# A change to a kernel

A Trainium2 kernel in raw Bass. Each change is traced through the code before it is run; then its result is given, and at the end why.

## The inputs

From the reference program:

~~~python
D_MODEL = 1024
BATCH = 1
SEQ = 4096
DEPTH = 2
N_MIXERS = 2
N_SSM_LAYERS = (DEPTH + 1) // 2
N_CONV_LAYERS = DEPTH // 2
SSM_WIDTH = D_MODEL
SSM_GROUP = 16
SSM_GROUPS = SSM_WIDTH // SSM_GROUP
SSM_STATE = 64
SSM_CHUNK = 128
DT_MIN = 0.001
DT_MAX = 0.1
CONV_WIDTH = D_MODEL
CONV_K = 3
N_GROUPS = 4
EXPERTS_PER_GROUP = 8
N_EXPERTS = N_GROUPS * EXPERTS_PER_GROUP
TOP_K = 2
D_EXPERT = D_MODEL // 2
RMS_EPS = 1e-6
kernel_name = 'hybrid_s5_shortconv_hier_moe'
_drawn_inputs = setup_inputs
def setup_inputs(seed: int = 0) -> dict:
    f32 = jnp.float32
    key = jax.random.key(seed)
    ks = jax.random.split(key, 32)
    def nrm(k, shape, scale):
        return jax.random.normal(k, shape, f32) * scale
    n_idx = jnp.arange(SSM_STATE, dtype=f32)
    ssm_shape = (N_SSM_LAYERS, SSM_GROUPS, SSM_STATE)
    return {
        'x': nrm(ks[0], (BATCH, SEQ, D_MODEL), 1.0),
        'c': nrm(ks[1], (BATCH, D_MODEL), 1.0),
        'ada_w': nrm(ks[2], (DEPTH, D_MODEL, 6 * D_MODEL), 0.1 * D_MODEL ** -0.5),
        'ada_b': nrm(ks[3], (DEPTH, 6 * D_MODEL), 0.02),
        'norm1_g': 1.0 + nrm(ks[4], (DEPTH, D_MODEL), 0.02),
        'norm2_g': 1.0 + nrm(ks[5], (DEPTH, D_MODEL), 0.02),
        'ssm_w_in': nrm(ks[6], (N_SSM_LAYERS, D_MODEL, SSM_WIDTH), D_MODEL ** -0.5),
        'ssm_lam_re': -0.5 + nrm(ks[7], ssm_shape, 0.01),
        'ssm_lam_im': math.pi * n_idx + nrm(ks[8], ssm_shape, 0.01),
        'ssm_log_dt': jax.random.uniform(ks[9], (N_SSM_LAYERS, SSM_GROUPS), f32,
                                         math.log(DT_MIN), math.log(DT_MAX)),
        'ssm_b_re': nrm(ks[10], (N_SSM_LAYERS, SSM_GROUPS, SSM_STATE, SSM_GROUP), (2 * SSM_GROUP) ** -0.5),
        'ssm_b_im': nrm(ks[11], (N_SSM_LAYERS, SSM_GROUPS, SSM_STATE, SSM_GROUP), (2 * SSM_GROUP) ** -0.5),
        'ssm_c_re': nrm(ks[12], (N_SSM_LAYERS, SSM_GROUPS, SSM_GROUP, SSM_STATE), SSM_STATE ** -0.5),
        'ssm_c_im': nrm(ks[13], (N_SSM_LAYERS, SSM_GROUPS, SSM_GROUP, SSM_STATE), SSM_STATE ** -0.5),
        'ssm_d': nrm(ks[14], (N_SSM_LAYERS, SSM_WIDTH), 1.0),
        'ssm_w_glu': nrm(ks[15], (N_SSM_LAYERS, SSM_WIDTH, 2 * D_MODEL), SSM_WIDTH ** -0.5),
        'conv_w_in': nrm(ks[16], (N_CONV_LAYERS, D_MODEL, 3 * CONV_WIDTH), D_MODEL ** -0.5),
        'conv_w': nrm(ks[17], (N_CONV_LAYERS, CONV_K, CONV_WIDTH), CONV_K ** -0.5),
        'conv_w_out': nrm(ks[18], (N_CONV_LAYERS, CONV_WIDTH, D_MODEL), CONV_WIDTH ** -0.5),
        'moe_wg': nrm(ks[19], (DEPTH, D_MODEL, N_GROUPS), D_MODEL ** -0.5),
        'moe_bg': nrm(ks[20], (DEPTH, N_GROUPS), 0.01),
        'moe_we': nrm(ks[21], (DEPTH, D_MODEL, N_EXPERTS), D_MODEL ** -0.5),
        'moe_be': nrm(ks[22], (DEPTH, N_EXPERTS), 0.01),
        'moe_w1': nrm(ks[23], (DEPTH, N_EXPERTS, D_MODEL, D_EXPERT), D_MODEL ** -0.5),
        'moe_w3': nrm(ks[24], (DEPTH, N_EXPERTS, D_MODEL, D_EXPERT), D_MODEL ** -0.5),
        'moe_w2': nrm(ks[25], (DEPTH, N_EXPERTS, D_EXPERT, D_MODEL), D_EXPERT ** -0.5),
        'final_g': 1.0 + nrm(ks[26], (D_MODEL,), 0.02),
    }
def setup_inputs(seed=0):
    import zlib
    import numpy as np
    out = dict(_drawn_inputs(seed))
    spreads = {}
    factors = {}
    for name, (base, spread) in spreads.items():
        noise = np.random.default_rng([zlib.crc32(name.encode()), seed]).standard_normal(out[name].shape)
        drawn = base * np.exp(spread * noise) if base else spread * noise
        out[name] = __import__('jax').numpy.asarray(drawn.astype(out[name].dtype))
    for name, factor in factors.items():
        out[name] = (out[name] * factor).astype(out[name].dtype)
    return out
~~~

## The kernel

This version passes the check below. Parts that the changes do not touch are left out, as marked.

~~~python
from contextlib import ExitStack
import numpy as np
import concourse.bass as bass
from concourse import mybir
F32 = mybir.dt.float32
F32R = mybir.dt.float32r
I32 = mybir.dt.int32
ALU = mybir.AluOpType
ACT = mybir.ActivationFunctionType
AX = mybir.AxisListType
P = 128
D = 1024
KD = D // P
T = 4096
NT = T // P
HALF = 512
L = T // P
G, S, CH = 64, 64, 16
# ... lines 19 to 21 left out
NG, EG, NE = 4, 8, 32
FE = 512
KF = FE // P
TILES = 2 * T // P + NE - 1
SLOTS = (TILES + 1) * P
EPS = 1e-6
MOD = 6 * D
SH1, SC1, G1, SH2, SC2, G2 = range(6)
class Chain:
    def __init__(self, eng, sem, base=0):
        self.eng, self.sem, self.base, self.n = eng, sem, base, 0
    def __call__(self, ins):
        self.n += 1
        ins.then_inc(self.sem, 1)
        self.eng.wait_ge(self.sem, self.base + self.n)
def at(i, s, d=0):
    return i + (s + d) // 2, (s + d) % 2
def pairs(eng, n, body):
    body(0, True, False)
    with eng.Fori(1, n - 1) as i:
        body(i, False, False)
    body(n - 1, False, True)
class Core:
    def __init__(self, nc, ctx):
        self.nc, self.ctx = nc, ctx
    def sem(self, name, n=None):
        if n is None:
            return self.nc.alloc_semaphore(name)
        return [self.nc.alloc_semaphore(f"{name}{i}") for i in range(n)]
    def phase(self, build, *args, **kw):
        with self.nc.cleanup_on_exit():
            build(self, *args, **kw)
    def sb(self, ctx, name, shape, dt=F32):
        return ctx.enter_context(self.nc.sbuf_tensor(name, shape, dt))
    def sbs(self, ctx, name, n, shape, dt=F32):
        return [self.sb(ctx, f"{name}{i}", shape, dt) for i in range(n)]
    def raw_low(self, ctx, name, shape):
        at_byte = -(-self.nc.sbuf_base // 32) * 32
        raw = self.sb(ctx, name + "_raw", shape)
        return raw, self.nc.alloc_sbuf_tensor_at(name + "_lo", shape, F32R, offset=at_byte)
    def ps(self, ctx, name, shape):
        return ctx.enter_context(self.nc.psum_tensor(name, shape, F32))
def product(pe, out, lhs, rhs, start, stop):
    (lh, ll), (rh, rl) = lhs, rhs
    pe.matmul(out, lh, rl, start=start, stop=False)
    pe.matmul(out, ll, rh, start=False, stop=False)
    return pe.matmul(out, lh, rh, start=False, stop=stop)
def row(ap, a, n):
    return ap[:, a:a + n].broadcast_to([P, n])
def constants(core, ident):
    nc = core.nc
    step = core.sem("ident_step")
    with nc.Block() as block:
        @block.gpsimd
        def _(pool):
            c = Chain(pool, step)
            c(pool.memset(ident[:], 0.0))
            c(pool.affine_select(out=ident[:], in_=ident[:], compare_op=ALU.not_equal, fill=1.0,
                                 base=0, pattern=[[-1, P]], channel_multiplier=1))
# ... lines 81 to 83 left out
    c_ld, b_ld, w_ld = core.sem("c_loaded"), core.sem("ada_b_loaded"), core.sem("ada_w_loaded", 2)
# ... lines 85 to 91 left out
        mod = core.sb(ctx, "mod_row", [1, 2, MOD])
        ps = [core.ps(ctx, f"mod_ps{l}", [P, HALF]) for l in range(2)]
        block = ctx.enter_context(nc.Block())
# ... lines 95 to 107 left out
        def _(act):
            act.wait_ge(c_ld, 16)
            act.activation(cond[:, 1, :], cond[:, 0, :], ACT.Silu).then_inc(cond_ready, 1)
# ... lines 111 to 144 left out
    const_ld, w_ld, x_ld = core.sem("a_const_loaded"), core.sem("a_w_loaded"), core.sem("a_x_loaded", 2)
    w_hi_ready, w_ready = core.sem("a_w_hi_ready"), core.sem("a_w_split")
    step, var, std = core.sem("a_dve_step"), core.sem("a_var_ready", 2), core.sem("a_std_ready", 2)
# ... lines 148 to 153 left out
        gain, shift = core.sb(ctx, "a_gain", [P, D]), core.sb(ctx, "a_shift", [P, D])
        scale = core.sb(ctx, "a_scale", [P, D])
        w_raw, w_lo = core.raw_low(ctx, "a_w", [P, KD, D])
        w_hi = core.sb(ctx, "a_w_hi", [P, KD, D], F32R)
        xb = core.sbs(ctx, "a_x", 2, [P, D])
        hn = core.sbs(ctx, "a_hn", 2, [P, D])
# ... lines 160 to 166 left out
        block = ctx.enter_context(nc.Block())
# ... lines 168 to 180 left out
        def _(pool):
            pool.sem_inc(stage_free, 1)
            with pool.Fori(0, NT // BLK) as n:
                pool.wait_ge(blk_ready, BLK * n + BLK)
                pool.dma_start(u_view[bass.ds(n, 1)].squeeze(0), stage[:]).then_inc(blk_stored, 16)
                pool.wait_ge(blk_stored, 16 * n + 16)
                pool.sem_inc(stage_free, 1)
# ... lines 188 to 217 left out
            def body(i, first, last):
                for s in range(2):
                    if not (last and s == 1):
                        low(*at(i, s, 1))
                    if not last:
                        norm(*at(i, s, 2))
# ... lines 224 to 246 left out
            def body(i, first, last):
                for s in range(2):
                    if not (last and s == 1):
                        transposes(*at(i, s, 1))
                    products(i, s)
# ... lines 252 to 282 left out
            def body(i, first, last):
                for s in range(2):
                    if not (last and s == 1):
                        high(*at(i, s, 1))
                    if not last:
                        std_of(*at(i, s, 2))
                    evacuate(i, s)
            pairs(act, NT // 2, body)
def ssm_tables(core, ident, lam_re, lam_im, log_dt, b_re, b_im, c_re, c_im, d_skip, tab):
# ... lines 292 to 296 left out
    step, pre, tp, done = core.sem("t_dve_step"), core.sem("t_rows_ready"), core.sem("t_transposed"), core.sem("t_done")
    to_act, to_dve = core.sem("t_for_act"), core.sem("t_from_act")
    sw = core.sem("t_swap_step")
    with ExitStack() as ctx:
# ... lines 301 to 304 left out
        X, Y = core.sb(ctx, "t_bx", [P, G, CH]), core.sb(ctx, "t_by", [P, G, CH])
        tmp, tmp2 = core.sb(ctx, "t_tmp", [P, G, CH]), core.sb(ctx, "t_tmp2", [P, G, CH])
        ab = core.sb(ctx, "t_ab", [P, 14, G])
# ... lines 308 to 311 left out
        block = ctx.enter_context(nc.Block())
# ... lines 313 to 331 left out
        def _(pool):
            c = Chain(pool, sw)
            c(pool.memset(tab.swap[:], 0.0))
            for off in (-S, S):
                c(pool.affine_select(out=tab.swap[:], in_=tab.swap[:], compare_op=ALU.not_equal, fill=1.0,
                                     base=off, pattern=[[-1, P]], channel_multiplier=1))
        @block.tensor
        def _(pe):
            pe.wait_ge(ld, loads)
            pe.transpose(ps_l[:].rearrange("p a g -> p (a g)"), lam[:].rearrange("p a s -> p (a s)"), ident[:])
            pe.wait_ge(pre, 1)
            for n in range(2):
                for a in range(8):
                    last = pe.transpose(ps_c[n][:, a, :], crow[:, n, a, :, :].rearrange("p h s -> p (h s)"), ident[:])
            last.then_inc(tp, 1)
# ... lines 347 to 447 left out
    tabs, zeroed = core.sem("s_tables", 2), core.sem("s_zeroed")
# ... lines 449 to 464 left out
        R = [core.sbs(ctx, f"s_r{b}_", BG, [P, L, CH]) for b in range(2)]
# ... lines 466 to 473 left out
        block = ctx.enter_context(nc.Block())
# ... lines 475 to 564 left out
            def body(i, first, last):
                for s in range(2):
                    if not (last and s == 1):
                        ii, ss = at(i, s, 1)
                        dve.wait_ge(batch_done, 2 * ii + ss)
                        prepare(ii, ss)
# ... lines 571 to 700 left out
def project(core, ident, tag, layer, glu, src, w, x_view, norm_g, wg, bg, we, be, mod_dram, x1_dram, hn_dram, logits):
    nc = core.nc
    sem = lambda name, n=None: core.sem(f"{tag}_{name}", n)
    NB_ = (4 if glu else 2)
    const_ld, w_ld, s_ld, x_ld = sem("const_loaded"), sem("w_loaded", KD), sem("src_loaded", 2), sem("x_loaded", 2)
    w_hi_ready, w_split, step = sem("w_hi"), sem("w_split"), sem("dve_step")
# ... lines 707 to 710 left out
    ht_psum, ht_out, lg_psum, lg_out = sem("hT_in_psum"), sem("hT_out"), sem("logits_in_psum"), sem("logits_out")
    with ExitStack() as ctx:
        sb = lambda name, shape, dt=F32: core.sb(ctx, f"{tag}_{name}", shape, dt)
        sbs = lambda name, n, shape, dt=F32: core.sbs(ctx, f"{tag}_{name}", n, shape, dt)
# ... lines 715 to 717 left out
        gate1, gain, shift = sb("gate1", [P, D]), sb("gain", [P, D]), sb("shift", [P, D])
        wr, br = sb("router", [P, KD, NL]), sb("router_bias", [P, NL])
        srcb = sbs("src", 2, [P, KD, P])
        xb, hn = sbs("x", 2, [P, D]), sbs("hn", 2, [P, D])
        h_hi, h_lo = sbs("sT_hi", 2, [P, KD, P], F32R), sbs("sT_lo", 2, [P, KD, P], F32R)
        acc = sb("acc", [P, 2, HALF])
        hT = sb("hT", [P, KD, P])
# ... lines 725 to 727 left out
        pH = core.ps(ctx, f"{tag}_pH", [P, KD, P])
        accf = acc[:].rearrange("p a b -> p (a b)")
        block = ctx.enter_context(nc.Block())
# ... lines 731 to 776 left out
        def _(dve):
            dve.wait_ge(const_ld, 8 * 16)
            base = 2
# ... lines 780 to 822 left out
            def body(i, first, last):
                for s in range(2):
                    if not (last and s == 1):
                        low(*at(i, s, 1))
                    if not first:
                        out_logits(*at(i, s, -2))
                    finish(i, s)
# ... lines 830 to 833 left out
        def _(act):
# ... lines 835 to 868 left out
            def body(i, first, last):
# ... lines 870 to 880 left out
        def _(pe):
            pe.sem_inc(ht_psum, 1)
            pe.sem_inc(out_read, 1)
            def turned(i, s):
                pe.wait_ge(s_ld[s], 16 * i + 16)
                pe.wait_ge(tlo[(s + 1) % 2], i + 1 + (0 if s == 0 else 1))
                for k in range(KD):
                    last = pe.transpose(pT[:, k, :], srcb[s][:, k, :], ident[:])
                last.then_inc(tp[s], 1)
# ... lines 890 to 899 left out
            def turned_hn(i, s):
# ... lines 901 to 906 left out
                last.then_inc(ht_psum, 1)
            def router(i, s):
                n = 2 * i + s
                pe.wait_ge(ht_out, n + 2)
# ... lines 911 to 916 left out
            def body(i, first, last):
                for s in range(2):
# ... lines 919 to 923 left out
                    if not (first and s == 0):
                        turned_hn(*at(i, s, -1))
            pairs(pe, NT // 2, body)
# ... lines 927 to 943 stand in the diff
        m1, m2, gp = sb("m1", [P, NT, 1]), sb("m2", [P, NT, 1]), sb("gp", [P, NT, 1])
# ... lines 945 to 947 left out
        OH = [sb(f"oh{k}", [P, NT, NE]) for k in range(2)]
# ... lines 949 to 955 stand in the diff
        block = ctx.enter_context(nc.Block())
        flat = lambda a: a.rearrange("p a b -> p (a b)")
        @block.gpsimd
        def _(pool):
            c = Chain(pool, istep)
            c(pool.memset(ones[:], 1.0))
# ... lines 962 to 968 stand in the diff
            pool.wait_ge(zero_st, 16)
# ... lines 970 to 976 left out
        def _(act):
            act.wait_ge(to_act, 1)
            act.activation(g4[:], g4[:], ACT.Exp).then_inc(to_dve, 1)
            act.wait_ge(to_act, 2)
            act.activation(a3[:], a3[:], ACT.Exp).then_inc(to_dve, 1)
        @block.tensor
        def _(pe):
            pe.wait_ge(mask_ready, 1)
            for lhs, out in ((upper, pr), (ones, pc)):
                for h in range(2):
# ... lines 987 to 999 stand in the diff
            tt, ts, red, copy = dve.tensor_tensor, dve.tensor_scalar, dve.tensor_reduce, dve.tensor_copy
            bc = lambda a, n: a.broadcast_to([P, NT, n])
            def first_of(values, best, n, out):
                t_ = tmp[:, :, 0:n]
                c(tt(t_, values, bc(best, n), ALU.is_equal))
# ... lines 1005 to 1013 stand in the diff
            dve.sem_inc(to_act, 1)
# ... lines 1015 to 1060 left out
            while h < NE:
                c(copy(y[:, 0:h], x[:, 0:h]))
# ... lines 1063 to 1074 stand in the diff
            c(tt(V[:], V[:], x[:].unsqueeze(1).broadcast_to([P, NT, NE]), ALU.add))
            for k in range(2):
                c(tt(OH[k][:], OH[k][:], V[:], ALU.mult))
# ... lines 1078 to 1235 stand in the diff
        junk = sb("junk", [P, D])
        eps = sb("eps", [P, 1])
        stat = sbs("stat", 2, [P, 4])
        hT = sbs("hT", 2, [P, KD, P])
        pT = [core.ps(ctx, f"{tag}_pT{s}", [P, KD, P]) for s in range(2)]
        block = ctx.enter_context(nc.Block())
# ... lines 1242 to 1249 left out
        def _(sp):
            def load(i, s):
                sp.dma_start(xb[s][:], tile_of(x1_view, i, s)).then_inc(x_ld[s], 16)
            def store(i, s):
                sp.wait_ge(hn_ready[s], i + 1)
                if last_layer:
                    sp.dma_start(tile_of(out_view, i, s), hn[s][:]).then_inc(x_st[s], 16)
                else:
# ... lines 1258 to 1264 stand in the diff
                load_mod(sp, mod_dram, layer + 1, SH1, shift[:], const_ld)
            load(0, 0)
# ... lines 1267 to 1279 left out
        def _(pool):
            with pool.Fori(0, NT // 2) as i:
                for s in range(2):
                    n = 2 * i + s
                    pool.wait_ge(summed, n + 1)
                    for k in range(2):
                        pool.tensor_copy(ix[s][k][:], pos[:, bass.ds(n, 1), k]).then_inc(ix_ready, 1)
                    pool.wait_ge(ix_ready, 2 * n + 2)
                    pool.sem_inc(gath, 1)
                    for k in range(2):
                        pool.indirect_dma_start(og[s][k][:], None, o_dram,
                                                bass.IndirectOffsetOnAxis(ap=ix[s][k][:, 0:1], axis=0)) \
                            .then_inc(o_ld[s], 16)
        @block.scalar
        def _(act):
# ... lines 1295 to 1304 stand in the diff
                act.activation(junk[:], xb[s][:], ACT.Square, accum_out=stat[s][:, 0:1]).then_inc(squares, 1)
                act.wait_ge(squares, n + 1)
                act.activation(stat[s][:, 1:2], stat[s][:, 0:1], ACT.Sqrt, scale=1.0 / D, bias=eps[:, 0:1]) \
                   .then_inc(std, 1)
            def out_t(i, s):
                act.wait_ge(tp, 2 * i + s + 3)
                if not (isinstance(i, int) and i == 0):
# ... lines 1312 to 1322 stand in the diff
            pairs(act, NT // 2, body)
            if not last_layer:
                out_t(NT // 2 - 1, 1)
        if not last_layer:
            @block.tensor
            def _(pe):
                pe.sem_inc(tp, 2)
                with pe.Fori(0, NT // 2) as i:
                    for s in range(2):
                        pe.wait_ge(hn_ready[s], i + 1)
                        pe.wait_ge(t_out[s], i + 1)
                        for k in range(KD):
                            last = pe.transpose(pT[s][:, k, :], hn[s][:, k * P:(k + 1) * P], ident[:])
                        last.then_inc(tp, 1)
# ... lines 1337 to 1363 stand in the diff
                        dve.wait_ge(x_st[s], 16 * i)
                else:
# ... lines 1366 to 1370 left out
                else:
                    c(stt(out=hn[s][:], in0=xb[s][:], scalar=stat[s][:, 2:3], in1=gain[:],
                          op0=ALU.mult, op1=ALU.mult))
                    tt(hn[s][:], hn[s][:], shift[:], ALU.add).then_inc(hn_ready[s], 1)
            lastcall = [False]
            add(0, 0)
            def body(i, first, last):
                for s in range(2):
                    if last and s == 1:
                        lastcall[0] = True
                    else:
                        add(*at(i, s, 1))
                    norm(i, s)
            pairs(dve, NT // 2, body)
def conv_in(core, tag, w_in, conv_w, hnT_dram, z_dram):
    nc = core.nc
    NC_, MC = 4, 2
    W = P * MC
    TB = T // HALF
    sem = lambda name, n=None: core.sem(f"{tag}_{name}", n)
    w_ld, w_hi_r, w_split, cw_ld = sem("w_loaded", 2), sem("w_hi"), sem("w_split"), sem("taps_loaded")
    r_ld, r_hi, r_lo = sem("r_loaded", 2), sem("r_hi"), sem("r_split")
    mm, c_out, used, step = sem("bank"), sem("c_out"), sem("banks_read"), sem("dve_step")
    z_ready, z_go, z_st = sem("z_ready"), sem("z_stores"), sem("z_stored", 2)
    with ExitStack() as ctx:
        sb = lambda name, shape, dt=F32: core.sb(ctx, f"{tag}_{name}", shape, dt)
        sbs = lambda name, n, shape, dt=F32: core.sbs(ctx, f"{tag}_{name}", n, shape, dt)
# ... lines 1398 to 1405 left out
        block = ctx.enter_context(nc.Block())
# ... lines 1407 to 1410 left out
        def _(sp):
            def weights(c):
                for k in range(KD):
                    sp.dma_start(w_raw[c % 2][:, k, :, :], w_view[c][:, k, :, :]).then_inc(w_ld[c % 2], 16)
# ... lines 1415 to 1433 left out
        def _(act):
# ... lines 1435 to 1449 left out
            for c in range(NC_):
                if c + 1 < NC_:
                    split_w(c + 1)
                def body(i, first, last):
# ... lines 1454 to 1490 left out
        def _(dve):
# ... lines 1492 to 1507 left out
            for c in range(NC_):
                if c + 1 < NC_:
                    split_w(c + 1)
                base = c * (TB * MC * per + 1)
                Chain(dve, step, base)(dve.memset(u[0][:, :, 0:2], 0.0))
                base += 1
                def body(i, first, last):
                    for s in range(2):
# ... lines 1516 to 1518 left out
                        for m in range(MC):
# ... lines 1520 to 1525 left out
                            if not isinstance(b, int) or b >= 1:
                                dve.wait_ge(z_st[m], 16 * b)
# ... lines 1528 to 1537 left out
def program(nc, x, c, ada_w, ada_b, norm1_g, norm2_g, ssm_w_in, ssm_lam_re, ssm_lam_im, ssm_log_dt, ssm_b_re,
            ssm_b_im, ssm_c_re, ssm_c_im, ssm_d, ssm_w_glu, conv_w_in, conv_w, conv_w_out, moe_wg, moe_bg, moe_we,
            moe_be, moe_w1, moe_w3, moe_w2, final_g, out):
    dram = lambda name, shape, dt=F32: nc.dram_tensor(name, shape, dt).ap()
    mod = dram("mod", [2, MOD])
    u = dram("u", [G, P, L * CH])
# ... lines 1544 to 1560 stand in the diff
        with ExitStack() as ssm:
# ... lines 1562 to 1578 left out
def kernel(**inputs):
# ... lines 1580 to 1585 left out
    for name in _INS:
        a = _np.ascontiguousarray(inputs[name])
        arrays[f"in_{name}_dram"] = a
        args.append(nc.dram_tensor(f"in_{name}_dram", a.shape, _mybir.dt.from_np(a.dtype), kind="ExternalInput").ap())
    for i, (shape, dtype) in enumerate(_OUTS):
        dt = _mybir.dt.from_np(_np.dtype(dtype))
        args.append(nc.dram_tensor(f"out_{i}_dram", shape, dt, kind="ExternalOutput").ap())
# ... lines 1593 to 1595 left out
~~~

## The check

Each version is built for the chip and then run in the instruction-level simulator with its race detector on. The run must end, and the outputs must be finite and agree with the reference within bounds. A version can fail by a data race, a semaphore race, a deadlock, NaN or inf, wrong values, a read of memory that it has not written, or a refusal by the build. The simulator fills memory that was never written with NaN and refuses most reads of bytes that still belong to an earlier tile.

## Change 1, to the kernel above

~~~diff
--- before.py
+++ after.py
@@ -927,17 +927,15 @@
             router(NT // 2 - 1, 0)
             turned_hn(NT // 2 - 1, 1)
             router(NT // 2 - 1, 1)
-def routing(core, tag, logits, pos, wts, experts_row, slot_dram, tile_dram):
+def routing(core, tag, logits, pos, wts, table, slot_dram):
     nc = core.nc
     sem = lambda name: core.sem(f"{tag}_{name}")
     step, istep, to_act, to_dve = sem("dve_step"), sem("pool_step"), sem("for_act"), sem("from_act")
     mask_ready, counted, zero_st, pos_ready, sc_st = sem("mask"), sem("counted"), sem("zeroed"), sem("pos_ready"), sem("scattered")
-    te_ready, te_st, te_ld = sem("tile_experts"), sem("tile_stored"), sem("tile_loaded")
     with ExitStack() as ctx:
         sb = lambda name, shape, dt=F32: core.sb(ctx, f"{tag}_{name}", shape, dt)
         upper, ones = sb("upper", [P, P]), sb("ones", [P, P])
         io_i, io = sb("iota_i", [P, EG], I32), sb("iota", [P, EG])
-        ip_i, ip = sb("iota_p_i", [P, 1], I32), sb("iota_p", [P, 1])
         tok = sb("token", [P, NT], I32)
         zt = sb("zeros", [P, TILES + 1], I32)
         a1, a2, a3 = sb("t1", [P, NT, 1]), sb("t2", [P, NT, 1]), sb("t3", [P, NT, 1])
@@ -949,7 +947,6 @@
         M, C0, C1_, V = (sb(n, [P, NT, NE]) for n in ("mask", "c0", "c1", "v"))
         ti, tf, tg = sb("tiles_i", [P, NE], I32), sb("tiles", [P, NE]), sb("tiles2", [P, NE])
         own = sb("own", [P, NE])
-        te_f, te_i = sb("te_f", [P, 1]), sb("te_i", [P, 1], I32)
         posf = sb("posf", [P, NT, 2])
         pr = core.ps(ctx, f"{tag}_rank", [P, NT * NE])
         pc = core.ps(ctx, f"{tag}_count", [P, NT * NE])
@@ -962,7 +959,6 @@
             c(pool.affine_select(out=upper[:], in_=ones[:], compare_op=ALU.is_gt, fill=0.0, base=0,
                                  pattern=[[1, P]], channel_multiplier=-1))
             c(pool.iota(io_i[:], pattern=[[1, EG]], base=-EG, channel_multiplier=0))
-            c(pool.iota(ip_i[:], pattern=[[0, 1]], base=0, channel_multiplier=1))
             c(pool.iota(tok[:], pattern=[[P, NT]], base=0, channel_multiplier=1))
             c(pool.memset(zt[:], 0))
             pool.dma_start(slot_dram.rearrange("(p n) one -> p (n one)", p=P), zt[:]).then_inc(zero_st, 16)
@@ -987,13 +983,6 @@
                     last = pe.matmul(out[:, h * HALF:(h + 1) * HALF], lhs[:], flat(M[:])[:, h * HALF:(h + 1) * HALF],
                                      start=True, stop=True)
             last.then_inc(counted, 1)
-        @block.sync
-        def _(sp):
-            sp.wait_ge(te_ready, 1)
-            sp.dma_start(tile_dram, te_i[:], allow_slow_non_contiguous=True).then_inc(te_st, 16)
-            sp.wait_ge(te_st, 16)
-            sp.dma_start(experts_row[:], tile_dram.rearrange("n one -> one n")).then_inc(te_ld, 16)
-            sp.wait_ge(te_ld, 16)
         @block.vector
         def _(dve):
             c = Chain(dve, step)
@@ -1005,9 +994,8 @@
                 c(tt(t_, t_, io[:, 0:n].unsqueeze(1).broadcast_to([P, NT, n]), ALU.mult))
                 c(red(a2[:], t_, AX.X, ALU.min))
                 c(tt(out, io[:, 0:n].unsqueeze(1).broadcast_to([P, NT, n]), bc(a2[:], n), ALU.is_equal))
-            dve.wait_ge(istep, 6)
+            dve.wait_ge(istep, 5)
             c(copy(io[:], io_i[:]))
-            c(copy(ip[:], ip_i[:]))
             gl = logits[:, :, 0:NG]
             c(red(m1[:], gl, AX.X, ALU.max))
             c(tt(g4[:], gl, bc(m1[:], NG), ALU.subtract))
@@ -1063,12 +1051,11 @@
                 c(tt(y[:, h:], x[:, h:], x[:, 0:NE - h], ALU.add))
                 x, y = y, x
                 h *= 2
-            c(ts(y[:], x[:], ip[:, 0:1], None, ALU.is_le))
-            c(red(te_f[:], y[:], AX.X, ALU.add))
-            c(ts(te_f[:], te_f[:], float(NE - 1), None, ALU.min))
-            c(copy(te_i[:], te_f[:]))
-            dve.sem_inc(te_ready, 1)
+            c(copy(table[:, 2 * NE:], x[0:1, NE - 1:NE]))
             c(tt(x[:], x[:], own[:], ALU.subtract))
+            c(copy(table[:, 0:NE], x[0:1, :]))
+            c(ts(own[:], own[:], -1.0, None, ALU.add))
+            c(copy(table[:, NE:2 * NE], own[0:1, :]))
             c(ts(x[:], x[:], float(P), None, ALU.mult))
             c(tt(flat(V[:]), flat(src[:]), pc[:], ALU.subtract))
             c(tt(flat(V[:]), flat(V[:]), pr[:], ALU.add))
@@ -1078,158 +1065,229 @@
                 c(red(posf[:, :, k:k + 1], OH[k][:], AX.X, ALU.add))
             c(copy(pos[:], posf[:]))
             dve.sem_inc(pos_ready, 1)
-def experts(core, ident, tag, layer, w1, w3, w2, experts_row, slot_dram, hn_dram, o_dram):
+def experts(core, ident, tag, layer, w1, w3, w2, mod_dram, table, slot_dram, hn_dram, o_dram):
     nc = core.nc
     sem = lambda name, n=None: core.sem(f"{tag}_{name}", n)
-    w_ld, w_used = sem("w_loaded", 2), sem("w_used", 2)
-    ix_ld, x_ld, gath = sem("idx_loaded", 2), sem("rows_loaded", 2), sem("gathers")
-    xt_psum, xt_out, ab, hh = sem("xT_in_psum"), sem("xT_out"), sem("ab_in_psum"), sem("h_ready")
-    sil, ht_psum, ht_out, o_psum, o_out = sem("silu"), sem("hT_in_psum"), sem("hT_out"), sem("o_in_psum"), sem("o_out")
-    o_st = sem("o_stored", 2)
+    CQ = KD // 2
+    w13_ld, w13_hi, w13_lo = [sem(f"w13_loaded{s}_", CQ) for s in range(2)], sem("w13_hi"), sem("w13_lo")
+    w2_ld, w2_hi, w2_lo = sem("w2_loaded", 2), sem("w2_hi"), sem("w2_lo")
+    gate_ld, gate_ready = sem("gate_loaded"), sem("gate_ready")
+    ix_ld, x_ld, gath = sem("idx_loaded"), sem("rows_loaded"), sem("gathers")
+    xt_psum, xt_hi, xt_lo, ab, hh = sem("xT_in_psum"), sem("xT_hi"), sem("xT_lo"), sem("ab_in_psum"), sem("h_ready")
+    sil, ht_psum, ht_hi, ht_lo = sem("silu"), sem("hT_in_psum"), sem("hT_hi"), sem("hT_lo")
+    o_psum, o_out, o_st = sem("o_in_psum"), sem("o_out"), sem("o_stored")
     with ExitStack() as ctx:
         sb = lambda name, shape, dt=F32: core.sb(ctx, f"{tag}_{name}", shape, dt)
-        sbs = lambda name, n, shape, dt=F32: core.sbs(ctx, f"{tag}_{name}", n, shape, dt)
-        W1, W3, W2 = sbs("w1", 2, [P, KD, FE]), sbs("w3", 2, [P, KD, FE]), sbs("w2", 2, [P, KF, D])
-        ix = sbs("idx", 2, [P, 1], I32)
-        xg = sbs("rows", 2, [P, D])
-        xT = sb("xT", [P, KD, P])
+        split = lambda name, shape: core.raw_low(ctx, f"{tag}_{name}", shape) + (sb(name + "_hi", shape, F32R),)
+        W13 = [split(f"w13_{s}", [P, 2, KD, FE]) for s in range(2)]
+        W2 = split("w2", [P, 2, KF, HALF])
+        gate2 = sb("gate2", [P, 2, HALF])
+        ix, xg = sb("idx", [P, 1], I32), sb("rows", [P, D])
+        xT_hi, xT_lo = sb("xT_hi", [P, KD, P], F32R), sb("xT_lo", [P, KD, P], F32R)
         h = sb("h", [P, FE])
-        hT = sb("hT", [P, KF, P])
-        ob = sbs("o", 2, [P, 2, HALF])
+        hT_hi, hT_lo = sb("hT_hi", [P, KF, P], F32R), sb("hT_lo", [P, KF, P], F32R)
+        ob = sb("o", [P, 2, HALF])
         pX = core.ps(ctx, f"{tag}_pX", [P, KD, P])
-        pA, pB, pH = (core.ps(ctx, f"{tag}_{n}", [P, HALF]) for n in ("pA", "pB", "pH"))
+        pA, pB = (core.ps(ctx, f"{tag}_{n}", [P, HALF]) for n in ("pA", "pB"))
+        pH = core.ps(ctx, f"{tag}_pH", [P, KF, P])
         pO = core.ps(ctx, f"{tag}_pO", [P, 2, HALF])
         block = ctx.enter_context(nc.Block())
         slots = slot_dram.rearrange("(n p) one -> n p one", p=P)
         o_view = o_dram.rearrange("(n p) d -> n p (d)", p=P)
-        n_tiles = TILES + 1
+        w13_view = [w[layer].rearrange("e (q k p) n -> e q p k n", k=2, p=P) for w in (w1, w3)]
+        w2_view = w2[layer].rearrange("e (k p) (n f) -> e n p k f", p=P, f=HALF)
+        of = lambda view, e: view[bass.ds(e, 1)].squeeze(0)
+        def span(eng, e):
+            return (eng.value_load(table[0:1, bass.ds(e, 1)], min_val=0, max_val=TILES - 1),
+                    eng.value_load(table[0:1, bass.ds(e + NE, 1)], min_val=0, max_val=TILES - 1))
         @block.sync
         def _(sp):
-            with sp.Fori(0, n_tiles // 2) as i:
-                for s in range(2):
-                    e = bass.ds(sp.value_load(experts_row[0:1, bass.ds(2 * i + s, 1)], min_val=0, max_val=NE - 1), 1)
-                    sp.wait_ge(w_used[s], i + 1)
-                    sp.dma_start(W1[s][:], w1[layer, e].squeeze(0).rearrange("(k p) n -> p k n", p=P)).then_inc(w_ld[s], 16)
-                    sp.dma_start(W3[s][:], w3[layer, e].squeeze(0).rearrange("(k p) n -> p k n", p=P)).then_inc(w_ld[s], 16)
-                    sp.dma_start(W2[s][:], w2[layer, e].squeeze(0).rearrange("(k p) n -> p k n", p=P)).then_inc(w_ld[s], 16)
+            def load_w13(e, s):
+                for q in range(CQ):
+                    for m in range(2):
+                        sp.dma_start(W13[s][0][:, m, 2 * q:2 * q + 2, :], of(w13_view[m], e)[q]) \
+                          .then_inc(w13_ld[s][q], 16)
+            def load_w2(e, n):
+                sp.dma_start(W2[0][:, n, :, :], of(w2_view, e)[n]).then_inc(w2_ld[n], 16)
+            sp.dma_start(gate2[:].rearrange("p a b -> p (a b)"), row(mod_dram[layer:layer + 1, :], G2 * D, D)) \
+              .then_inc(gate_ld, 16)
+            load_w13(0, 0)
+            def body(i, first, last):
+                for s in range(2):
+                    e = 2 * i + s
+                    if not (first and s == 0):
+                        t, _ = span(sp, e)
+                        sp.wait_ge(o_psum, 2 * t - 1)
+                    load_w2(e, 0)
+                    if not (first and s == 0):
+                        sp.wait_ge(o_psum, 2 * t)
+                    load_w2(e, 1)
+                    if not (last and s == 1):
+                        load_w13(e + 1, 1 - s)
+            pairs(sp, NE // 2, body)
         @block.gpsimd
         def _(pool):
-            with pool.Fori(0, n_tiles // 2) as i:
-                for s in range(2):
-                    t = 2 * i + s
-                    pool.dma_start(ix[s][:], slots[bass.ds(t, 1)].squeeze(0)).then_inc(ix_ld[s], 16)
-                    pool.wait_ge(ix_ld[s], 16 * i + 16)
-                    pool.wait_ge(xt_psum, t + 1)
-                    pool.sem_inc(gath, 1)
-                    pool.indirect_dma_start(xg[s][:], None, hn_dram, bass.IndirectOffsetOnAxis(ap=ix[s][:, 0:1], axis=0)) \
-                        .then_inc(x_ld[s], 16)
-                    pool.wait_ge(x_ld[s], 16 * i + 16)
+            n = pool.value_load(table[0:1, 2 * NE:2 * NE + 1], min_val=NE, max_val=TILES)
+            with pool.Fori(0, n + 1) as t:
+                pool.dma_start(ix[:], slots[bass.ds(t, 1)].squeeze(0)).then_inc(ix_ld, 16)
+                pool.wait_ge(ix_ld, 16 * t + 16)
+                pool.wait_ge(xt_psum, t + 1)
+                pool.sem_inc(gath, 1)
+                pool.indirect_dma_start(xg[:], None, hn_dram, bass.IndirectOffsetOnAxis(ap=ix[:, 0:1], axis=0)) \
+                    .then_inc(x_ld, 16)
+                pool.wait_ge(x_ld, 16 * t + 16)
         @block.tensor
         def _(pe):
-            pe.sem_inc(xt_psum, 2)
-            for s in range(2):
-                pe.sem_inc(w_used[s], 1)
-            def turned(i, s):
-                t = 2 * i + s
-                pe.wait_ge(x_ld[s], 16 * i + 16)
-                pe.wait_ge(xt_out, 2 * t + 2)
-                for k in range(KD):
-                    last = pe.transpose(pX[:, k, :], xg[s][:, k * P:(k + 1) * P], ident[:])
-                last.then_inc(xt_psum, 1)
-            def tile(i, s, more):
-                t = 2 * i + s
-                pe.wait_ge(w_ld[s], 48 * i + 48)
-                pe.wait_ge(xt_out, 2 * t + 4)
+            pe.sem_inc(xt_psum, 1)
+            pe.sem_inc(ht_psum, 1)
+            def turn_x(h_):
+                for k in range(4 * h_, 4 * h_ + 4):
+                    last = pe.transpose(pX[:, k, :], xg[:, k * P:(k + 1) * P], ident[:])
+                return last
+            def tile(t, e, s):
+                pe.wait_ge(xt_lo, 2 * t + 2)
                 pe.wait_ge(hh, t + 1)
-                for w, out in ((W1, pA), (W3, pB)):
+                for m, out in enumerate((pA, pB)):
                     for k in range(KD):
-                        last = pe.matmul(out[:], xT[:, k, :], w[s][:, k, :], start=k == 0, stop=k == KD - 1)
+                        last = product(pe, out[:], (xT_hi[:, k, :], xT_lo[:, k, :]),
+                                       (W13[s][2][:, m, k, :], W13[s][1][:, m, k, :]), k == 0, k == KD - 1)
                     last.then_inc(ab, 1)
-                if more:
-                    turned(*at(i, s, 1))
+                pe.wait_ge(x_ld, 16 * t + 32)
+                turn_x(0)
                 pe.wait_ge(hh, t + 2)
                 for k in range(KF):
-                    last = pe.transpose(pH[:, k * P:(k + 1) * P], h[:, k * P:(k + 1) * P], ident[:])
+                    last = pe.transpose(pH[:, k, :], h[:, k * P:(k + 1) * P], ident[:])
                 last.then_inc(ht_psum, 1)
-                pe.wait_ge(ht_out, t + 1)
-                pe.wait_ge(o_out, 2 * t + 2)
+                turn_x(1).then_inc(xt_psum, 1)
                 for n in range(2):
+                    pe.wait_ge(w2_lo, 4 * e + 2 * n + 2)
+                    pe.wait_ge(o_out, 2 * t + n + 1)
                     for k in range(KF):
-                        last = pe.matmul(pO[:, n, :], hT[:, k, :], W2[s][:, k, n * HALF:(n + 1) * HALF],
-                                         start=k == 0, stop=k == KF - 1)
+                        if n == 0 and k % 2 == 0:
+                            pe.wait_ge(ht_lo, 2 * t + k // 2 + 1)
+                        last = product(pe, pO[:, n, :], (hT_hi[:, k, :], hT_lo[:, k, :]),
+                                       (W2[2][:, n, k, :], W2[1][:, n, k, :]), k == 0, k == KF - 1)
                     last.then_inc(o_psum, 1)
-                pe.wait_ge(o_psum, 2 * t + 2)
-                pe.sem_inc(w_used[s], 1)
-            turned(0, 0)
-            def body(i, first, last):
-                for s in range(2):
-                    tile(i, s, not (last and s == 1))
-            pairs(pe, n_tiles // 2, body)
+            pe.wait_ge(x_ld, 16)
+            turn_x(0)
+            turn_x(1).then_inc(xt_psum, 1)
+            with pe.Fori(0, NE // 2) as i:
+                for s in range(2):
+                    e = 2 * i + s
+                    t0, rest = span(pe, e)
+                    pe.wait_ge(w13_lo, CQ * e + CQ)
+                    with pe.Fori(0, rest + 1) as j:
+                        tile(t0 + j, e, s)
         @block.scalar
         def _(act):
-            act.sem_inc(xt_out, 1)
-            act.sem_inc(o_out, 1)
-            def out_x(i, s):
-                t = 2 * i + s
-                act.wait_ge(xt_psum, t + 3)
-                act.wait_ge(ab, 2 * t) if not (isinstance(t, int) and t == 0) else None
-                act.activation(xT[:, 0:4, :], pX[:, 0:4, :], ACT.Copy).then_inc(xt_out, 1)
-            out_x(0, 0)
+            act.sem_inc(o_st, 16)
+            def split_w13(e, s, round_):
+                for q in range(CQ):
+                    act.wait_ge(w13_ld[s][q], 32 * round_ + 32)
+                    act.activation(W13[s][2][:, :, 2 * q:2 * q + 2, :], W13[s][0][:, :, 2 * q:2 * q + 2, :], ACT.Copy) \
+                       .then_inc(w13_hi, 1)
+            def split_w2(e):
+                for n in range(2):
+                    act.wait_ge(w2_ld[n], 16 * e + 16)
+                    for k in (0, 2):
+                        act.activation(W2[2][:, n, k:k + 2, :], W2[0][:, n, k:k + 2, :], ACT.Copy).then_inc(w2_hi, 1)
+            def out_x(t):
+                act.wait_ge(xt_psum, t + 2)
+                for q in range(2):
+                    act.activation(xT_hi[:, 4 * q:4 * q + 4, :], pX[:, 4 * q:4 * q + 4, :], ACT.Copy).then_inc(xt_hi, 1)
+            def tile(t):
+                act.wait_ge(ab, 2 * t + 1)
+                act.wait_ge(ht_psum, t + 1)
+                act.activation(h[:], pA[:], ACT.Silu).then_inc(sil, 1)
+                act.wait_ge(ht_psum, t + 2)
+                for q in range(2):
+                    act.activation(hT_hi[:, 2 * q:2 * q + 2, :], pH[:, 2 * q:2 * q + 2, :], ACT.Copy).then_inc(ht_hi, 1)
+                out_x(t + 1)
+                act.wait_ge(o_out, 2 * t + 4)
+                row_ = nc.s_assert_within(t, 0, TILES - 1, skip_runtime_bounds_check_because="no choice of experts "
+                                          "fills more than TILES tiles")
+                act.dma_start(of(o_view, row_), ob[:].rearrange("p a b -> p (a b)")).then_inc(o_st, 16)
+            out_x(0)
+            split_w13(0, 0, 0)
             def body(i, first, last):
                 for s in range(2):
-                    t = 2 * i + s
-                    act.wait_ge(ab, 2 * t + 1)
-                    act.wait_ge(ht_psum, t) if not (isinstance(t, int) and t == 0) else None
-                    act.activation(h[:], pA[:], ACT.Silu).then_inc(sil, 1)
+                    e = 2 * i + s
+                    t0, rest = span(act, e)
+                    split_w2(e)
+                    with act.If(rest > 0):
+                        with act.Fori(0, rest) as j:
+                            tile(t0 + j)
                     if not (last and s == 1):
-                        out_x(*at(i, s, 1))
-                    act.wait_ge(ht_psum, t + 1)
-                    act.wait_ge(o_psum, 2 * t) if not (isinstance(t, int) and t == 0) else None
-                    act.activation(hT[:].rearrange("p a b -> p (a b)"), pH[:], ACT.Copy).then_inc(ht_out, 1)
-                    act.wait_ge(o_psum, 2 * t + 1)
-                    act.wait_ge(o_st[s], 16 * i) if not (isinstance(i, int) and i == 0) else None
-                    act.activation(ob[s][:, 0, :], pO[:, 0, :], ACT.Copy).then_inc(o_out, 1)
-                    act.wait_ge(o_out, 2 * t + 4)
-                    act.dma_start(o_view[bass.ds(t, 1)].squeeze(0), ob[s][:].rearrange("p a b -> p (a b)")).then_inc(o_st[s], 16)
-            pairs(act, n_tiles // 2, body)
-            for s in range(2):
-                act.wait_ge(o_st[s], 16 * (n_tiles // 2))
+                        split_w13(e + 1, 1 - s, at(i, s, 1)[0])
+                    tile(t0 + rest)
+            pairs(act, NE // 2, body)
+            n = act.value_load(table[0:1, 2 * NE:2 * NE + 1], min_val=NE, max_val=TILES)
+            act.wait_ge(o_st, 16 * n + 16)
         @block.vector
         def _(dve):
-            dve.sem_inc(xt_out, 1)
-            dve.sem_inc(o_out, 1)
             dve.sem_inc(hh, 1)
-            def out_x(i, s):
-                t = 2 * i + s
-                dve.wait_ge(xt_psum, t + 3)
-                dve.wait_ge(ab, 2 * t) if not (isinstance(t, int) and t == 0) else None
-                dve.tensor_copy(xT[:, 4:8, :], pX[:, 4:8, :]).then_inc(xt_out, 1)
-            out_x(0, 0)
+            dve.sem_inc(o_out, 2)
+            dve.wait_ge(gate_ld, 16)
+            dve.tensor_scalar(gate2[:], gate2[:], 1.0, None, ALU.add).then_inc(gate_ready, 1)
+            dve.wait_ge(gate_ready, 1)
+            def split_w13(e, s):
+                for q in range(CQ):
+                    dve.wait_ge(w13_hi, CQ * e + q + 1)
+                    c = slice(2 * q, 2 * q + 2)
+                    dve.tensor_tensor(W13[s][1][:, :, c, :], W13[s][0][:, :, c, :],
+                                      W13[s][2][:, :, c, :].bitcast(F32), ALU.subtract).then_inc(w13_lo, 1)
+            def split_w2(e):
+                for n in range(2):
+                    for k in (0, 2):
+                        dve.wait_ge(w2_hi, 4 * e + 2 * n + k // 2 + 1)
+                        dve.tensor_tensor(W2[1][:, n, k:k + 2, :], W2[0][:, n, k:k + 2, :],
+                                          W2[2][:, n, k:k + 2, :].bitcast(F32), ALU.subtract).then_inc(w2_lo, 1)
+            def out_x(t):
+                for q in range(2):
+                    dve.wait_ge(xt_hi, 2 * t + q + 1)
+                    dve.tensor_tensor(xT_lo[:, 4 * q:4 * q + 4, :], pX[:, 4 * q:4 * q + 4, :],
+                                      xT_hi[:, 4 * q:4 * q + 4, :].bitcast(F32), ALU.subtract).then_inc(xt_lo, 1)
+            def tile(t):
+                dve.wait_ge(ab, 2 * t + 2)
+                dve.wait_ge(sil, t + 1)
+                dve.tensor_tensor(h[:], h[:], pB[:], ALU.mult).then_inc(hh, 1)
+                for q in range(2):
+                    dve.wait_ge(ht_hi, 2 * t + q + 1)
+                    dve.tensor_tensor(hT_lo[:, 2 * q:2 * q + 2, :], pH[:, 2 * q:2 * q + 2, :],
+                                      hT_hi[:, 2 * q:2 * q + 2, :].bitcast(F32), ALU.subtract).then_inc(ht_lo, 1)
+                out_x(t + 1)
+                for n in range(2):
+                    dve.wait_ge(o_psum, 2 * t + n + 1)
+                    if n == 0:
+                        dve.wait_ge(o_st, 16 * t + 16)
+                    dve.tensor_tensor(ob[:, n, :], pO[:, n, :], gate2[:, n, :], ALU.mult).then_inc(o_out, 1)
+            out_x(0)
+            split_w13(0, 0)
             def body(i, first, last):
                 for s in range(2):
-                    t = 2 * i + s
-                    dve.wait_ge(ab, 2 * t + 2)
-                    dve.wait_ge(sil, t + 1)
-                    dve.tensor_tensor(h[:], h[:], pB[:], ALU.mult).then_inc(hh, 1)
+                    e = 2 * i + s
+                    t0, rest = span(dve, e)
+                    split_w2(e)
+                    with dve.If(rest > 0):
+                        with dve.Fori(0, rest) as j:
+                            tile(t0 + j)
                     if not (last and s == 1):
-                        out_x(*at(i, s, 1))
-                    dve.wait_ge(o_psum, 2 * t + 2)
-                    dve.wait_ge(o_st[s], 16 * i) if not (isinstance(i, int) and i == 0) else None
-                    dve.tensor_copy(ob[s][:, 1, :], pO[:, 1, :]).then_inc(o_out, 1)
-            pairs(dve, n_tiles // 2, body)
+                        split_w13(e + 1, 1 - s)
+                    tile(t0 + rest)
+            pairs(dve, NE // 2, body)
 def combine(core, ident, tag, layer, pos, wts, o_dram, x1_dram, mod_dram, gain_src, x2_dram=None, hnT_dram=None,
             out=None):
     nc = core.nc
     last_layer = out is not None
     sem = lambda name, n=None: core.sem(f"{tag}_{name}", n)
     const_ld, x_ld, o_ld = sem("const_loaded"), sem("x_loaded", 2), sem("rows_loaded", 2)
-    ix_ready, gath, scaled, step = sem("idx_ready"), sem("gathers"), sem("scaled"), sem("dve_step")
+    ix_ready, gath, step = sem("idx_ready"), sem("gathers"), sem("dve_step")
     summed, squares, std, eps_set = sem("summed"), sem("squares"), sem("std"), sem("eps_set")
     x_st, hn_ready, tp, t_out, t_st = sem("x_stored", 2), sem("hn_ready", 2), sem("transposed"), sem("hT_out", 2), sem("hT_stored", 2)
     with ExitStack() as ctx:
         sb = lambda name, shape, dt=F32: core.sb(ctx, f"{tag}_{name}", shape, dt)
         sbs = lambda name, n, shape, dt=F32: core.sbs(ctx, f"{tag}_{name}", n, shape, dt)
-        gate2, gain, shift, scale = sb("gate2", [P, D]), sb("gain", [P, D]), sb("shift", [P, D]), sb("scale", [P, D])
+        gain, shift, scale = sb("gain", [P, D]), sb("shift", [P, D]), sb("scale", [P, D])
         ix = [sbs(f"idx{s}_", 2, [P, 1], I32) for s in range(2)]
         og = [sbs(f"rows{s}_", 2, [P, D]) for s in range(2)]
         xb, hn = sbs("x", 2, [P, D]), sbs("hn", 2, [P, D])
@@ -1258,7 +1316,6 @@
                     sp.dma_start(tile_of(x2_view, i, s), xb[s][:]).then_inc(x_st[s], 16)
                     sp.wait_ge(t_out[s], i + 2)
                     sp.dma_start(tile_of(hT_view, i, s), hT[s][:]).then_inc(t_st[s], 16)
-            sp.dma_start(gate2[:], row(mod_dram[layer:layer + 1, :], G2 * D, D)).then_inc(const_ld, 16)
             sp.dma_start(gain[:], row(gain_src, 0, D)).then_inc(const_ld, 16)
             if not last_layer:
                 load_mod(sp, mod_dram, layer + 1, SC1, scale[:], const_ld)
@@ -1295,10 +1352,6 @@
             if not last_layer:
                 for s in range(2):
                     act.sem_inc(t_out[s], 1)
-            def scale_first(i, s):
-                act.wait_ge(o_ld[s], 32 * i + 32)
-                act.activation(og[s][0][:], og[s][0][:], ACT.Copy, scale=wts[:, bass.ds(2 * i + s, 1), 0]) \
-                   .then_inc(scaled, 1)
             def std_of(i, s):
                 n = 2 * i + s
                 act.wait_ge(summed, n + 3)
@@ -1312,11 +1365,8 @@
                     act.wait_ge(t_st[s], 16 * i)
                 act.activation(hT[s][:], pT[s][:], ACT.Copy).then_inc(t_out[s], 1)
             act.wait_ge(eps_set, 1)
-            scale_first(0, 0)
             def body(i, first, last):
                 for s in range(2):
-                    if not (last and s == 1):
-                        scale_first(*at(i, s, 1))
                     std_of(i, s)
                     if not last_layer and not (first and s == 0):
                         out_t(*at(i, s, -1))
@@ -1337,27 +1387,26 @@
         @block.vector
         def _(dve):
             dve.memset(eps[:], EPS).then_inc(eps_set, 1)
-            dve.wait_ge(const_ld, 32 if last_layer else 64)
+            dve.wait_ge(const_ld, 16 if last_layer else 48)
             c = Chain(dve, step)
-            c(dve.tensor_scalar(gate2[:], gate2[:], 1.0, None, ALU.add))
             if not last_layer:
                 fold_scale(dve, c, gain[:], scale[:])
             base = c.n
             dve.sem_inc(summed, 2)
             stt, tt = dve.scalar_tensor_tensor, dve.tensor_tensor
-            steps = 3 if last_layer else 4
+            steps = 2 if last_layer else 3
             def add(i, s):
                 n = 2 * i + s
-                c = Chain(dve, step, base + (steps * n - (steps - 2) if not isinstance(n, int) or n else 0))
-                dve.wait_ge(scaled, n + 1)
+                c = Chain(dve, step, base + (steps * n - (steps - 1) if not isinstance(n, int) or n else 0))
                 dve.wait_ge(x_ld[s], 16 * i + 16)
-                c(stt(out=og[s][0][:], in0=og[s][1][:], scalar=wts[:, bass.ds(n, 1), 1], in1=og[s][0][:],
+                dve.wait_ge(o_ld[s], 32 * i + 32)
+                c(stt(out=xb[s][:], in0=og[s][0][:], scalar=wts[:, bass.ds(n, 1), 0], in1=xb[s][:],
                       op0=ALU.mult, op1=ALU.add))
-                c(tt(og[s][0][:], og[s][0][:], gate2[:], ALU.mult))
-                tt(xb[s][:], og[s][0][:], xb[s][:], ALU.add).then_inc(summed, 1)
+                stt(out=xb[s][:], in0=og[s][1][:], scalar=wts[:, bass.ds(n, 1), 1], in1=xb[s][:],
+                    op0=ALU.mult, op1=ALU.add).then_inc(summed, 1)
             def norm(i, s):
                 n = 2 * i + s
-                c = Chain(dve, step, base + steps * n + 2 + (2 if not lastcall[0] else 0))
+                c = Chain(dve, step, base + steps * n + (1 if lastcall[0] else 2))
                 dve.wait_ge(std, n + 1)
                 if last_layer:
                     if not (isinstance(i, int) and i == 0):
@@ -1544,17 +1593,17 @@
     y, hn, hnT, zT = dram("y", [T, D]), dram("hn", [T, D]), dram("hnT", [D, T]), dram("zT", [D, T])
     x1, x2 = dram("x1", [T, D]), dram("x2", [T, D])
     o = dram("expert_rows", [SLOTS, D])
-    slots, tile_e = dram("slot_token", [SLOTS, 1], I32), dram("tile_expert", [P, 1], I32)
+    slots = dram("slot_token", [SLOTS, 1], I32)
     rows = lambda a: a.rearrange("(n p) d -> n p d", p=P)
     with ExitStack() as ctx:
         core = Core(nc, ctx)
         ident = core.sb(ctx, "ident", [P, P])
         logits = core.sb(ctx, "logits", [P, NT, NL])
         pos, wts = core.sb(ctx, "pos", [P, NT, 2], I32), core.sb(ctx, "wts", [P, NT, 2])
-        experts_row = core.sb(ctx, "experts_row", [1, P], I32)
+        table = core.sb(ctx, "expert_table", [1, 2 * NE + 1], I32)
         def moe(layer):
-            core.phase(routing, f"r{layer}", logits, pos, wts, experts_row, slots, tile_e)
-            core.phase(experts, ident, f"m{layer}", layer, moe_w1, moe_w3, moe_w2, experts_row, slots, hn, o)
+            core.phase(routing, f"r{layer}", logits, pos, wts, table, slots)
+            core.phase(experts, ident, f"m{layer}", layer, moe_w1, moe_w3, moe_w2, mod, table, slots, hn, o)
         core.phase(constants, ident)
         core.phase(modulation, c, ada_w, ada_b, mod)
         core.phase(ssm_input, ident, x, norm1_g, ssm_w_in, mod, u)
~~~

### Trace

1. The hunks, in order.
   - `routing` loses `ip`, `te_*`, the sync block and `tile_dram`. The `istep` wait goes from 6 to 5. The vector block now writes `table` [1, 65] I32: starts in 0..31, counts less one in 32..63, total in 64.
   - `experts` is rewritten with split F32R weights (`W13`, `W2`), the gate folded in, single `xg`/`ix`/`ob`, and loops whose length comes from `table`.
   - `combine` drops `gate2`, `scale_first` and `scaled`. `const_ld` goes to 16/48, `steps` to 2/3, and the chain bases change.
   - `program` swaps `experts_row` and `tile_e` for `table`.

2. Is `istep` 5 right? The Pool chain is memset ones, affine_select, iota `io_i`, iota `tok`, memset `zt`, which makes five. One iota was removed, so 6-1=5.

3. Table contents. `x` is the inclusive sum when `table[:, 2 * NE:]` is copied. After `x - own` it holds the starts. `own - 1` then goes to columns 32..63, and `own` has no printed use afterwards. Each write is a chained `c(...)`, so it has completed before `pos_ready`. The code that forms `own` is left out. An expert with no tile would give -1 against `min_val=0`. The average load is 8192/32 = 256 rows per expert, so an empty expert is unlikely with these inputs. The total is at most (8192+32*127)/128, or 95 = TILES.

4. Space in `experts`, in bytes per partition.
   - `W13`: 2*(32768+32768) = 131072. `W2`: 32768.
   - `gate2`, `xg`, `xT_hi`, `xT_lo`, `ob`: 5*4096 = 20480. `h`, `hT_hi`, `hT_lo`: 6144.
   - The sum is 190464. Persistent `ident`, `logits`, `pos`, `wts` and `table` add near 6000.
   - This is about 196.5 thousand against about 212,800 usable.
   - PSUM is pX 2, pA 1, pB 1, pH 1, pO 2: 7 of 8 banks.

5. Row gather. `xt_psum` starts at 1, and turning tile t raises it to t+2. Pool waits t+1, so gather 0 goes at once and gather 1 waits for turn 0. Pool makes n+1 gathers. On the last tile t=n-1 the PE waits `x_ld` 16n+16, exactly n+1 gathers. With n=95, slot tile 95 is the last of 96, zero-filled or scattered by routing. `ix` is rewritten only after `x_ld` for the previous trip.

6. xT and pX. `out_x(t)` waits `xt_psum` t+2. Activation copies bank 0 and then bank 1, and the vector engine follows one half behind, on the other bank. The PE waits `xt_lo` 2t+2 before matmul t, so both banks are free when `turn_x(0)` and `turn_x(1)` write them for t+1. `xT_hi` is rewritten only at `xt_psum` t+3, raised by a transpose issued after tile t's matmuls. The Trainium skill's TensorE page says MATMULs start and complete in program order.

7. h and hT.
   - Silu of tile t waits `ht_psum` t+1, so transposes t-1 have read `h`. The PE writes pA/pB after `hh` t+1, meaning tile t-1's product was formed.
   - pH is rewritten after `ht_lo` 2t, waited in tile t-1 at k=2. `hT_hi` is rewritten at `ht_psum` t+2, raised behind tile t-1's products.

8. pH is [P, 4, 128] fp32, which is 2048 bytes and one bank. Activation issues `hT_hi` for q=0 and then q=1 with no wait between. The vector engine starts its q=0 subtraction at `ht_hi` 2t+1. So can it read pH[:, 0:2] while activation reads pH[:, 2:4]? Yes, nothing prevents it. The addresses are disjoint and both are reads, so no datum is raced. Yet the Trainium skill's PSUM page counts two engines reading one bank and quadrant together as a collision on the chip. Whether the check's detector treats two reads so is not shown. This stays open as a risk.

9. Output. `o_out` starts at 2. The PE waits 2t+n+1, so bank n of tile t-1 has been read. The vector engine waits `o_st` 16t+16: 16 preset plus t stores. Activation waits `o_out` 2t+4 before storing. At the end 16n+16 covers all n stores. The preset `act.sem_inc(o_st, 16)` goes against the DMA page's rule that a DMA semaphore be 0 at first DMA use. Only one store is in flight, and `dve.wait_ge(o_st, 16 * t + 16)` precedes the next, so each threshold still means the full landing of every earlier store.

10. Weights.
    - For e=1, with t its first tile, SP waits `o_psum` 2t-1, then 2t. The first frees W2 half 0 and the second half 1 and all of expert 0. It then loads W13 of e=2 into slot 0, last used by expert 0.
    - `w13_ld[s][q]` gains 32 per round. The round passed is `at(i, s, 1)[0]`: e=1 round 0, e=2 round 1, e=31 round 15.
    - The low part overwrites raw in place, after `w13_hi`. The PE waits `w13_lo` 4e+4 and `w2_lo` 4e+2n+2.

11. Can these wait in a circle? Activation splits e+1 before the last tile of e. That load needs only `o_psum` at the end of e-1, already reached once e's tiles run. With `rest` = 0 the `If` is skipped and the split still precedes tile t0, while the PE waits for its silu. `split_w2(e)` needs `o_psum` 2t0, raised by tile t0-1, whose products ask nothing of expert e but its W13 split, covered above. No cycle forms.

12. `combine` counts.
    - Before add n there are n adds and n-1 norms: n+(n-1)(steps-1) = steps*n-(steps-1), as written.
    - Before norm n there are n+2 adds, or n+1 on the last, giving steps*n plus 2 or 1.
    - Waits that left with `scale_first`: `o_ld` 32i+32 is now on the vector engine before the first `stt`.
    - The gather into `og[s]` waits `summed` n+1, which with the preset 2 means add n-2 has finished, its first read closed by the chain.

13. Values: x1 + w0*g*o0 + w1*g*o1 equals the old g*(w0*o0+w1*o1)+x1. Unfilled tiles of `o_dram` are no longer written, and routed positions lie in filled tiles only.

14. Weighing. Order, counts, space and arithmetic close. What stands is the read-read overlap on the pH bank, a conflict if the detector counts reads against reads; the preset `o_st` and an empty expert are lesser risks. The riskiest new write is the reuse of W13 and W2 storage, closed by `sp.wait_ge(o_psum, 2 * t - 1)` and `sp.wait_ge(o_psum, 2 * t)`. The forecast is a pass, with a bank conflict on pH as the likeliest failure.

Verdict before the run: it passes the check (chance of passing: 62 in 100).

### Result

The version failed with a data race.

~~~text
PsumBankConflict: PSUM bank conflict (core 0): DVE READ(m0_pH) and the earlier Activation READ(m0_pH) both use PSUM bank 4, partitions 0-31, and nothing orders them: the earlier instruction is Activation instruction #1092 and engine DVE is only synchronized with Activation instructions through #1091.
Prior Instruction I-7443 : ACT Activation out=[dt.float32r@m0_hT_hi_set+256:[[512, 128], [1, 256]]] in=[dt.float32@m0_pH_set+256:[[512, 128], [1, 256]], 0, 1, 0] func=ActivationFunctionType.Copy  update:S[m0_hT_hi]++1
Current Instruction I-8124 : DVE TensorTensor wait:S[m0_hT_hi]>=R[DVE_tmp_8121] out=[dt.float32r@m0_hT_lo_set:[[512, 128], [1, 256]]] in=[dt.float32@m0_pH_set:[[512, 128], [1, 256]], dt.float32@m0_hT_hi_set:[[512, 128], [1, 256]]] op=AluOpType.subtract  update:S[m0_hT_lo]++1
~~~

## Trying a fix

Step 8 found this fault. The message's pair is the vector engine's `hT_lo` subtraction reading `m0_pH` in bank 4 and Activation #1092, the second `hT_hi` copy; the vector engine is synchronized only through #1091, the first copy.

~~~diff
--- before.py
+++ after.py
@@ -1252,6 +1252,6 @@
                 dve.wait_ge(sil, t + 1)
                 dve.tensor_tensor(h[:], h[:], pB[:], ALU.mult).then_inc(hh, 1)
+                dve.wait_ge(ht_hi, 2 * t + 2)
                 for q in range(2):
-                    dve.wait_ge(ht_hi, 2 * t + q + 1)
                     dve.tensor_tensor(hT_lo[:, 2 * q:2 * q + 2, :], pH[:, 2 * q:2 * q + 2, :],
                                       hT_hi[:, 2 * q:2 * q + 2, :].bitcast(F32), ALU.subtract).then_inc(ht_lo, 1)
~~~

With `ht_hi` at 2t+2 both Activation reads of pH are over before either subtraction. Activation issues both copies without waiting on the vector engine, so no circle forms, and the next copies follow transposes that wait for `ht_lo` 2t+2. The halves of `pX` are separate banks, as are `pA`, `pB` and the halves of `pO`. Counts and space do not change. The remaining risk is a later fault hidden behind this early stop, in the table-driven loops or in `combine`. Chance of passing: 84 in 100.

The patched version ran through, but was refused by a rule of the check.

~~~text
negative_wait: it waits on a semaphore against a negative constant, or a register that may be negative, for which a chip waits for ever: leave such a wait out: ['SP_tmp_14237', 'SP_tmp_14288', 'SP_tmp_14362', 'SP_tmp_14422', 'SP_tmp_14456', 'SP_tmp_6798', 'SP_tmp_6849', 'SP_tmp_6919', 'SP_tmp_6977', 'SP_tmp_7011']
loaded_wait: it waits on a semaphore against a value that is loaded from memory and that nothing bounds; a chip waits for ever on a negative one: load it with value_load(min_val=, max_val=), which asserts them, or wait against max(value, 0): ['SP_tmp_14237', 'SP_tmp_14288', 'SP_tmp_14362', 'SP_tmp_14422', 'SP_tmp_14456', 'SP_tmp_6798', 'SP_tmp_6849', 'SP_tmp_6919', 'SP_tmp_6977', 'SP_tmp_7011']
~~~

### A second try, on top of the first

The first fault is gone: the patched version ran through, and a second fault shows that the early stop hid. The message refuses ten SP registers as waits that may be negative. `span` bounds the loaded start `t` only by 0..TILES - 1, so `sp.wait_ge(o_psum, 2 * t - 1)`, added by the change, may ask for -1. That wait is built five times a layer: once in the first trip, where expert 0 skips it, twice in the loop and twice in the last trip. Two layers give the ten. The bound of `2 * t` is 0, so that wait is sound. A repair must keep the threshold nonnegative and still mean half 0 of tile t-1. Presetting `o_psum` to 1 and raising its three waits by one does both, and needs no claim that expert 0 is nonempty.

~~~diff
--- before.py
+++ after.py
@@ -1118,8 +1118,8 @@
                     if not (first and s == 0):
                         t, _ = span(sp, e)
-                        sp.wait_ge(o_psum, 2 * t - 1)
+                        sp.wait_ge(o_psum, 2 * t)
                     load_w2(e, 0)
                     if not (first and s == 0):
-                        sp.wait_ge(o_psum, 2 * t)
+                        sp.wait_ge(o_psum, 2 * t + 1)
                     load_w2(e, 1)
                     if not (last and s == 1):
@@ -1140,4 +1140,5 @@
         def _(pe):
             pe.sem_inc(xt_psum, 1)
+            pe.sem_inc(o_psum, 1)
             pe.sem_inc(ht_psum, 1)
             def turn_x(h_):
@@ -1258,5 +1259,5 @@
                 out_x(t + 1)
                 for n in range(2):
-                    dve.wait_ge(o_psum, 2 * t + n + 1)
+                    dve.wait_ge(o_psum, 2 * t + n + 2)
                     if n == 0:
                         dve.wait_ge(o_st, 16 * t + 16)
~~~

With the preset, `o_psum` reads 2t after half 0 of tile t-1, 2t+1 after half 1, and 2t+n+2 after half n of tile t. Each wait therefore counts the same products as before, and the smallest threshold SP can form is 0. No other printed line waits on `o_psum`. The risk is an off-by-one, which would race or stall, or a rule that still objects to the bounded load; the waits on `2 * t` drew no complaint, which weighs against it. Chance of passing: 93 in 100.

The patched version passed the check.

The run confirms both patches together: the pH conflict is gone and no SP wait is refused. The patched version was not run on a chip. The patches cure both faults. The first gives up the overlap of the q=0 subtraction with the q=1 copy; the second only shifts the count of `o_psum`. The old threshold is -1 only where `t` is 0 for an expert after expert 0, that is, where expert 0 has no tile. With at least one tile for expert 0 both forms wait for the same products, so the second patch removes a wait that the declared bound allows, not one that stopped the run. An expert with no tile would still break the `min_val=0` bound on `table[0:1, bass.ds(e + NE, 1)]`; whether one can occur rests on the left-out lines that form `own`.

## Why change 1 failed

The deciding rule stands in the Trainium skill's PSUM page and the check enforces it: two engines may not use one bank and quadrant together, reads against reads included, even at disjoint columns. Before change 1 only Activation read `pH`, in one `ACT.Copy`.

The page measures a ScalarE read overlapping a VectorE read as `PSUM_COLLISION`, with wrong data for the readers, so an overlap can spoil results on the chip too.

The second rule is the check's own: a threshold formed from a loaded value must be nonnegative over the whole range that its load declares, since a chip waits for ever on a negative one. What the routed data is likely to hold does not count. Before the change SP waited on `w_used[s]` against `i + 1`, a loop count that could not fall below 1.

The trace in hindsight. Step 8 found the exact pair, then left it open: "Whether the check's detector treats two reads so is not shown." Its phrase "no datum is raced" is false, since the page it cites says that colliding readers mostly get wrong data and that reads against reads count. Step 14 then forecast a pass against its own finding.

`pX` is shared in the same way, but each half, `4 * q:4 * q + 4`, fills its own bank, which step 6 noted for that buffer. The same test applied to `pH[:, 2 * q:2 * q + 2, :]` gives two halves of 1024 bytes in one bank.

Step 10 read the threshold 2t-1 correctly for what it frees, but did not set it beside the 0 that `span` allows for t. Step 3 had met an empty expert and judged it unlikely; that argument does not narrow a declared bound. The preset `act.sem_inc(o_st, 16)` stayed in the patched version, which passed.

To carry over. When a PSUM read is split into halves so that a second engine can follow one half behind, compute each half's bank: if both halves lie in one 2 KiB bank and quadrant, two unordered reads are a conflict even at disjoint columns. When a wait's threshold comes from a loaded value, put the declared minimum into it: the result must not be negative.
